# A change to a kernel

A Trainium2 kernel in raw Bass. Each change is traced through the code before it is run; then its result is given, and at the end why.

## The inputs

From the reference program:

~~~python
D_MODEL = 1024
BATCH = 1
SEQ = 256
DEPTH = 1
EPS = 1e-6
CHUNK = 64
GLA_HEADS = 4
GLA_DK = 128
GLA_DV = 256
GLA_QK = GLA_HEADS * GLA_DK
GLA_V = GLA_HEADS * GLA_DV
GLA_GATE_RANK = 16
GLA_GATE_TEMP = 16.0
RET_HEADS = 4
RET_DK = 256
RET_DV = 512
RET_QK = RET_HEADS * RET_DK
RET_V = RET_HEADS * RET_DV
ROPE_BASE = 10000.0
IN_SPLITS = (GLA_QK, GLA_QK, GLA_V, GLA_V, GLA_GATE_RANK, RET_QK, RET_QK, RET_V, RET_V, D_MODEL, D_MODEL)
D_IN = sum(IN_SPLITS)
N_GROUPS = 4
EXPERTS_PER_GROUP = 8
N_EXPERTS = N_GROUPS * EXPERTS_PER_GROUP
TOP_K_IN_GROUP = 2
EXPERT_HIDDEN = 512
EXPERT_BLOCK = 128
DEPTH_2 = 2
N_MIXERS = 2
N_HGRN_LAYERS = (DEPTH_2 + 1) // 2
N_MLA_LAYERS = DEPTH_2 // 2
RMS_EPS = 1e-6
HGRN_EXPAND = 128
HGRN_HEADS = D_MODEL // HGRN_EXPAND
HGRN_VDIM = D_MODEL // HGRN_HEADS
HGRN_CHUNK = 64
MLA_HEADS = D_MODEL // 128
MLA_NOPE = 128
MLA_ROPE = 64
MLA_QK_HEAD = MLA_NOPE + MLA_ROPE
MLA_V_HEAD = 128
MLA_Q_LORA = D_MODEL // 4
ROPE_THETA = 10000.0
def setup_inputs(seed=0):
    out = dict(first_inputs(seed))
    for name, value in second_inputs(seed + 1).items():
        if name != "x":
            out[name + "_2"] = value
    return out
def setup_inputs(seed=0):
    import zlib
    import numpy as np
    out = dict(_drawn_inputs(seed))
    spreads = {}
    factors = {'gla_norm_w': 2.866,
     'router_group_b': 2.753,
     'router_expert_b': 3.168,
     'norm_mix_2': 3.07,
     'norm_ffn_2': 2.961,
     'hgrn_out_norm_2': 4.305,
     'mla_q_a_norm_2': 8.0,
     'mla_kv_a_norm_2': 8.0,
     'mla_q_norm_2': 8.0,
     'mla_k_norm_2': 8.0,
     'ffn_conv_b_2': 5.889}
    for name, (base, spread) in spreads.items():
        noise = np.random.default_rng([zlib.crc32(name.encode()), seed]).standard_normal(out[name].shape)
        drawn = base * np.exp(spread * noise) if base else spread * noise
        out[name] = __import__('jax').numpy.asarray(drawn.astype(out[name].dtype))
    for name, factor in factors.items():
        out[name] = (out[name] * factor).astype(out[name].dtype)
    return out
~~~

## The kernel

This version passes the check below. Parts that the changes do not touch are left out, as marked.

~~~python
from contextlib import ExitStack
import numpy as np
import concourse.bass as bass
from concourse import mybir
F32 = mybir.dt.float32
F32R = mybir.dt.float32r
I32 = mybir.dt.int32
U32 = mybir.dt.uint32
U8 = mybir.dt.uint8
ALU = mybir.AluOpType
ACT = mybir.ActivationFunctionType
AX = mybir.AxisListType
P = 128
T = 256
D = 1024
EPS = 1e-6
# ... lines 17 to 24 left out
FT = 22
# ... lines 26 to 45 left out
    def inc(self, *key, by=1):
        self.n += by
        self.value[key] = self.n
        return self.sem, by
    def mark(self, *key):
        self.value[key] = self.n
    def got(self, *key):
        return self.sem, self.value.get(key)
class Engine:
    def __init__(self, engine):
        self.engine, self.passed = engine, {}
    def wait_ge(self, sem, value):
        if self.passed.get(sem.name, 0) < value:
            self.passed[sem.name] = value
            self.engine.wait_ge(sem, value)
# ... lines 61 to 76 left out
        self.tensor_reduce, self.reciprocal, self.memset = engine.tensor_reduce, engine.reciprocal, engine.memset
# ... lines 78 to 95 left out
    def wait_ge(self, sem, value):
        pass
    def then_inc(self, sem, value):
        return self
# ... lines 100 to 104 left out
        self.ap, self.taken = ap, []
# ... lines 106 to 120 left out
        before, fallback, after = build(quiet, quiet, quiet, quiet, quiet)
# ... lines 122 to 127 left out
        before, fallback, after = build(*engines)
# ... lines 129 to 137 left out
def layout(nc, io, out, new, banks_ps):
# ... lines 139 to 154 left out
    H = fixed.new([P, 2, D], F32, "H")
    xh_at = fixed.place
    XH, XL = fixed.new([P, 8, T], F32R, "XH"), fixed.new([P, 8, T], F32R, "XL")
# ... lines 158 to 164 left out
    st, epst, warmed, lbt = fixed.new([P, 64], F32, "st"), fixed.new([P, 1], F32, "eps"), fixed.new([P, 1], F32, "warmed"), fixed.new([P, 4, 8], F32, "lbt")
# ... lines 166 to 173 left out
    def PR(name, i, n=1):
        return prm[:, PCOL[name] + i:PCOL[name] + i + n]
    ident = C("ident")
# ... lines 177 to 254 left out
    def hi_of(u):
        x, y = units[u][1].shape[1], units[u][1].shape[2]
        return hi[slot_of(u)][:, 0:x * y].rearrange("p (x y) -> p x y", y=y)
    def lo_of(u):
        x, y = units[u][1].shape[1], units[u][1].shape[2]
        return lo[slot_of(u)][:, 0:x * y].rearrange("p (x y) -> p x y", y=y)
# ... lines 261 to 368 left out
    xs5 = at(oh_at, [P, 2, D], F32, "xs5")
    cc, cn = at(oh_at + 8192, [P, 2, 512], F32, "cc"), at(oh_at + 12288, [P, 2, 512], F32, "cn")
    kr, krot = m.new([P, 2, 64]), m.new([P, 2, 64])
    CH, CL = m.new([P, 4, T], F32R), m.new([P, 4, T], F32R)
    qn = at(m.place, [P, 8, T], F32, "qn")
    Kt, Qt, Vt = m.new([P, 2, 8, 192]), m.new([P, 2, 8, 192]), m.new([P, 2, 8, P])
# ... lines 375 to 378 left out
    junk, cs2 = [m.new([P, 256]) for _ in range(4)], m.new([P, 16])
    ms, ss, rr = m.new([P, 48]), m.new([P, 2, 2, 8]), m.new([P, 2, 2, 8])
    RAW = [new(f"raw{i}_landed") for i in range(2)]
    WH, WL, WU = new("w_hi_made"), new("w_lo_made"), new("w_unit_used")
# ... lines 383 to 385 left out
    NORM = Trio(new, "norm")
    MIX, GLA, RET, ANG, LB = (Trio(new, n) for n in ("mix", "gla", "ret", "angles", "lower_bound"))
    ROUTE, MOE, FALL = Trio(new, "route"), Trio(new, "experts"), Trio(new, "fallback")
# ... lines 389 to 391 left out
    FF, ML = [Trio(new, f"ffn{l}") for l in range(2)], Trio(new, "mla")
    LAST = Trio(new, "last_norm")
    def build(pe, dve, act, sp, pool):
        bank = [Bank(b) for b in banks_ps]
        b_ = [b.ap for b in bank]
# ... lines 397 to 407 left out
        def act_split(upto):
            while at_hi[0] < min(upto, len(units)):
                u = at_hi[0]
                at_hi[0] += 1
                t, v = units[u]
                act.wait_ge(*RAW[t % 2].got(t))
                if u >= N1 + 6 or 4 <= u < N1:
                    act.wait_ge(*WU.got(u - (4 if u < N1 else 6)))
                elif u >= N1 + 4:
                    act.wait_ge(*MOE.pe.got("dn", NE - 1, 1))
                elif u >= N1:
                    act.wait_ge(*MOE.pe.got(*w_used(slot_end[W_HI[(u - N1) // 2]])))
                act.activation(hi_of(u), v, ACT.Copy).then_inc(*WH.inc(u))
        def dve_split(upto):
            while at_lo[0] < min(upto, len(units)):
                u = at_lo[0]
                at_lo[0] += 1
                t, v = units[u]
                dve.wait_ge(*RAW[t % 2].got(t))
                dve.wait_ge(*WH.got(u))
                if N1 <= u < N1 + 4:
                    dve.wait_ge(*MOE.pe.got(*w_used(slot_end[W_LO[(u - N1) // 2]])))
                dve.tensor_tensor(lo_of(u), v, hi_of(u), ALU.subtract).then_inc(*WL.inc(u))
        def act_tile(u, n, ahead, sides=(), half=False):
# ... lines 432 to 436 left out
        def dve_tile(u, n, ahead, sides=(), half=False):
# ... lines 438 to 442 left out
        def act_wide(u, ahead, sides=()):
            act_split(u + 2 + ahead)
            step(*sides)
            step(*sides)
        def dve_wide(u, ahead, sides=()):
            dve_split(u + 2 + ahead)
            step(*sides)
            step(*sides)
        def re_unit(t, i):
            return 2 * (t - i % 2) + 1 + i % 2
        def three(dst, wh, wl, xh, xl, weights_move, start, stop):
            if weights_move:
                first, second, third = (xh, wh), (xl, wh), (xh, wl)
            else:
                first, second, third = (wh, xh), (wh, xl), (wl, xh)
            pe.matmul(dst, first[0], first[1], start=start, stop=False)
            pe.matmul(dst, second[0], second[1], start=False, stop=False)
            return pe.matmul(dst, third[0], third[1], start=False, stop=stop)
        def pe_tile(u, n, b, kt, xh, xl, ready, taken, sides=(), half=False):
# ... lines 462 to 477 left out
        def pe_wide(u, b, kt, n, xh, xl, ready, taken, sides=()):
            for s, key in bank[b].taken:
                pe.wait_ge(*s.got(*key))
            hk = kt // 2
            for t in range(2):
                for k in range(kt):
                    uu = u + k // hk
                    pe.wait_ge(*WH.got(uu))
                    pe.wait_ge(*WL.got(uu))
                    for s, key in ready(k):
                        pe.wait_ge(*s.got(*key))
                    done = three(b_[b][:, t * n:(t + 1) * n], hi_of(uu)[:, k % hk, :], lo_of(uu)[:, k % hk, :],
                                 xh[:, k, t * P:(t + 1) * P], xl[:, k, t * P:(t + 1) * P], True, k == 0, k == kt - 1)
                    if t == 1 and k == hk - 1:
                        done.then_inc(*WU.inc(u))
                if t == 1:
                    done.then_inc(*WU.inc(u + 1))
                step(*sides)
            bank[b].taken = taken
# ... lines 497 to 503 left out
        def act_norm(i, xs, wname, w0, after, between=None):
            S = NORM
            for s, key in after:
                act.wait_ge(*s.got(*key))
            act.activation(xs[:, 0, :], H[:, 0, :], ACT.Square, accum_out=st[:, 16:17]).then_inc(*S.act.inc(i, "sq"))
            act.wait_ge(*S.act.got(i, "sq"))
            act.wait_ge(*S.dve.got(i, "sq"))
            act.wait_ge(*EPSV.got("eps"))
            act.activation(st[:, 32:34], st[:, 16:18], ACT.Sqrt, bias=epst[:, 0:1], scale=1.0 / D).then_inc(*S.act.inc(i, "root"))
            act.wait_ge(*S.dve.got(i, "rstd"))
            act_norm_out(i, xs, H, wname, w0, between)
# ... lines 515 to 527 left out
        def dve_norm(i, xs, wname, w0, after, between=None):
            S = NORM
            for s, key in after:
                dve.wait_ge(*s.got(*key))
            dve.scalar_tensor_tensor(xs[:, 1, :], H[:, 1, :], 1.0, H[:, 1, :], ALU.mult, ALU.mult,
                                     accum_out=st[:, 17:18]).then_inc(*S.dve.inc(i, "sq"))
            dve.wait_ge(*S.act.got(i, "root"))
            dve.reciprocal(st[:, 0:2], st[:, 32:34]).then_inc(*S.dve.inc(i, "rstd"))
            dve.wait_ge(*S.dve.got(i, "rstd"))
            dve_norm_out(i, xs, H, wname, w0, between)
# ... lines 538 to 551 left out
        def pe_norm(i, xs):
            pe.wait_ge(*LD["cst"].got())
            for kk in range(0, 8, 2):
                b = bank[kk // 2]
                for s, key in b.taken:
                    pe.wait_ge(*s.got(*key))
                pe.wait_ge(*NORM.dve.got(i, "x", kk // 2))
                pe.wait_ge(*NORM.act.got(i, "x", kk // 2))
                for j in range(2):
                    for t in range(2):
                        k = kk + j
                        done = pe.transpose(b.ap[:, j * T + t * P:j * T + t * P + P], xs[:, t, k * P:(k + 1) * P], ident)
                done.then_inc(*NORM.pe.inc(i, "t", kk))
                b.taken = [(NORM.act, (i, "h", kk + 1)), (NORM.dve, (i, "l", kk + 1))]
# ... lines 566 to 595 left out
        def act_piece(i, p, wname, w0):
            act.wait_ge(*NORM.pe.got(i, "t", 2 * p))
            for j in range(2):
                k = 2 * p + j
                act.activation(XH[:, k, :], b_[4 + p][:, j * T:(j + 1) * T], ACT.Copy,
                               scale=PR(wname, w0 + k)).then_inc(*NORM.act.inc(i, "h", k))
# ... lines 602 to 626 left out
        def normed(i):
            return lambda k: [(NORM.act, (i, "h", k)), (NORM.dve, (i, "l", k))]
# ... lines 629 to 785 left out
        def act_rstd(X, n, src, sq, width, row, b, after, hold=()):
# ... lines 787 to 841 left out
        def act_gla():
# ... lines 843 to 845 left out
            for hp in range(2):
                act.wait_ge(*X.pe.got("gate", hp))
                for j in range(2):
                    h = 2 * hp + j
                    act.activation(gE[:, h * T:(h + 1) * T], b_[4 + hp][:, j * T:(j + 1) * T], ACT.Abs,
                                   bias=PR("gk_bias", h)).then_inc(*X.act.inc("abs", h))
# ... lines 852 to 1143 left out
        def act_mixer():
# ... lines 1145 to 1150 left out
            def keep(t, dst, func, name, i, scale=1.0):
                act.wait_ge(*WU.got(2 * t))
                act.activation(dst[:, 2 * i:2 * i + 2, :], b_[t % 4][:, :].rearrange("p (j n) -> p j n", j=2), func,
                               scale=scale).then_inc(*MIX.act.inc(name, i))
# ... lines 1155 to 1172 left out
            for i in range(8):
                act_wide(2 * t - 1, 2, sides)
                act.wait_ge(*WU.got(2 * t))
                for t_ in range(2):
                    act.activation(rv[:, t_, 256 * i:256 * i + 256], b_[t % 4][:, t_ * 256:t_ * 256 + 256], ACT.Copy,
                                   accum_out=vm[:, t_, i:i + 1]).then_inc(*MIX.act.inc("rv", i, t_))
# ... lines 1179 to 1210 left out
        def dve_mixer():
# ... lines 1212 to 1273 left out
            for i in range(4):
# ... lines 1275 to 1277 left out
                for c in range(256 // n):
                    hs = H[:, :, 256 * i + n * c:256 * i + n * c + n]
# ... lines 1280 to 1332 left out
        def act_squares(i, blocks):
            act.wait_ge(*MIX.dve.got("H", i))
            for t in blocks:
                act.activation(squared[:, 2 * i + t, :], H[:, t, 256 * i:256 * i + 256], ACT.Square,
                               accum_out=st[:, 40 + 4 * t + i:41 + 4 * t + i]).then_inc(*ROUTE.act.inc("sq", i, t))
# ... lines 1338 to 1340 left out
        def act_route():
            R = ROUTE.act
# ... lines 1343 to 1349 left out
            for q in range(2):
                for t in range(2):
                    part = slice(512 * q, 512 * q + 512)
                    act.activation(uP[:, t, part].rearrange("t (four p) -> t four p", four=4),
                                   H[:, t, part].rearrange("t (p four) -> t four p", four=4), ACT.Copy,
                                   scale=st[:, t:t + 1]).then_inc(*R.inc("uP", q, t))
# ... lines 1356 to 1369 left out
        def dve_route():
            R = ROUTE.dve
            dve.wait_ge(*R.got("g8"))
            dve.wait_ge(*MIX.dve.got("H", 3))
            dve.scalar_tensor_tensor(squared7[:, :], H[:, 1, 768:1024], 1.0, H[:, 1, 768:1024], ALU.mult, ALU.mult,
                                     accum_out=st[:, 47:48]).then_inc(*R.inc("sq"))
            dve.wait_ge(*R.got("sq"))
            dve.wait_ge(*ROUTE.act.got("sq", 3, 0))
            dve.tensor_reduce(st[:, 48:50], st[:, 40:48].rearrange("p (t i) -> p t i", t=2), AX.X, ALU.add).then_inc(*R.inc("sum"))
# ... lines 1379 to 1458 left out
        def act_gather(r, half):
# ... lines 1460 to 1462 left out
            for j in range(4):
                d = 4 * half + j
                act.activation(xg[r % 2][:, d, :], b_[x_bank[r, half]][:, 64 * j:64 * j + 64], ACT.Copy,
                               scale=PR("norm_ffn_x", d)).then_inc(*MOE.act.inc("x", r, d))
# ... lines 1467 to 1590 left out
        def dve_experts():
# ... lines 1592 to 1615 left out
            def combine(p_, last=None):
                for t_ in range(2):
                    for j in range(2):
                        n = 2 * t_ + j
                        hs = H[:, t_, 512 * j:512 * j + 512]
# ... lines 1621 to 1623 left out
                        dve.tensor_tensor(hs, hs, b_[c_bank(p_, n)][:, :], ALU.add).then_inc(*M.dve.inc("H", p_, n))
# ... lines 1625 to 1651 left out
        def sp_fallback():
            F = FALL
# ... lines 1654 to 1668 left out
        def pe_fallback():
            F = FALL
# ... lines 1671 to 1702 left out
        def act_fallback():
            F = FALL
# ... lines 1705 to 1719 left out
        def dve_fallback():
            F = FALL
# ... lines 1722 to 1725 left out
            for e in range(NE):
# ... lines 1727 to 1731 left out
                for n in range(4):
                    hs = H[:, n // 2, n % 2 * 512:n % 2 * 512 + 512]
# ... lines 1734 to 1739 left out
        def act_last_norm():
            S = LAST
            act_split(N1 + 1)
            def squares(x, src, t, j, col):
                act.activation(xs3[:, t, 512 * j:512 * j + 512], src[:, t, 512 * j:512 * j + 512], ACT.Square,
                               accum_out=st[:, col:col + 1]).then_inc(*S.act.inc(x, t, j))
# ... lines 1746 to 1759 left out
            dve.tensor_scalar(st[:, 26:28], st[:, 24:26], EPS / D, EPS * EPS, ALU.mult, ALU.add).then_inc(*S.dve.inc("eps"))
            dve.wait_ge(*S.act.got("g", 1, 1))
            dve.tensor_tensor(st[:, 30:32], st[:, 8:12:2], st[:, 9:12:2], ALU.add).then_inc(*S.dve.inc("sum"))
# ... lines 1763 to 1766 left out
        def act_first_out():
# ... lines 1768 to 1772 left out
            for t in range(2):
                act.wait_ge(*NORM.dve.got(3, "x", 3))
                act.activation(H[:, t, :], gained[:, t, :], ACT.Copy, scale=st[:, 4 + t:5 + t]).then_inc(*S.act.inc("H", t))
        def dve_first_out():
            S = LAST
            dve.wait_ge(*S.act.got("rootH"))
            dve.reciprocal(st[:, 4:6], st[:, 36:38]).then_inc(*S.dve.inc("rH"))
        def unit2(t):
            return N1 + 2 * t
        AHEAD = 4
# ... lines 1783 to 1788 left out
        def pool_after():
            pool.wait_ge(*NORM.dve.got(3, "l", 7))
# ... lines 1791 to 1793 left out
        def sp_after():
# ... lines 1795 to 1804 left out
            sp.wait_ge(*FF[1].dve.got("H", 1, 1))
            sp.dma_start(out.rearrange("b (t p) d -> p (b t) d", p=P), H[:, :, :]).then_inc(*LD["out"].inc(by=16))
            sp.wait_ge(*LD["out"].got())
        def pe_hgrn_heads(a):
            X, h0, part = HS[a], 4 * a, slice(4 * a * T, (4 * a + 4) * T)
# ... lines 1810 to 1825 left out
        def act_hgrn_heads(a):
            X, h0, part = HS[a], 4 * a, slice(4 * a * T, (4 * a + 4) * T)
# ... lines 1828 to 1830 left out
            for h in range(h0, h0 + 4):
                act.activation(E_[:, h * T:(h + 1) * T], k_[:, h, :], ACT.Ln, scale=lbt[:, 3, h:h + 1],
                               bias=lbt[:, 2, h:h + 1]).then_inc(*X.act.inc("ln", h - h0))
# ... lines 1834 to 1839 left out
            act.activation(g_[:, h0:h0 + 4, :], g_[:, h0:h0 + 4, :], ACT.Silu).then_inc(*X.act.inc("silu"))
            yield
            for h in range(4):
                act.wait_ge(*X.dve.got("scaled", h))
                act.activation(OH2[:, h0 + h, :], o_[:, h0 + h, :], ACT.Copy).then_inc(*X.act.inc("OH", h))
            yield
        def dve_hgrn_heads(a):
            X, h0, part = HS[a], 4 * a, slice(4 * a * T, (4 * a + 4) * T)
# ... lines 1848 to 1850 left out
            for h in range(h0, h0 + 4):
                dve.tensor_scalar(k_[:, h, :], k_[:, h, :], lbt[:, 1, h:h + 1], lbt[:, 3, h:h + 1], ALU.mult,
                                  ALU.add).then_inc(*X.dve.inc("k", h - h0))
# ... lines 1854 to 1870 left out
            for h in range(5):
# ... lines 1872 to 1876 left out
                if h:
                    g = h - 1
                    dve.wait_ge(*X.act.got("OH", g))
                    dve.tensor_tensor(OL2[:, h0 + g, :], o_[:, h0 + g, :], OH2[:, h0 + g, :], ALU.subtract).then_inc(*X.dve.inc("OL", g))
# ... lines 1881 to 1892 left out
        def dve_result(n, unit, made, w0):
            for i in range(4):
# ... lines 1895 to 1897 left out
                dve.wait_ge(*WU.got(unit(i) + 1))
                hs = H[:, :, 256 * i:256 * i + 256]
                dve.tensor_tensor(hs, hs, b_[i].rearrange("p (t n) -> p t n", t=2), ALU.add).then_inc(*made.inc("H", i))
# ... lines 1901 to 1921 left out
        def act_hgrn():
# ... lines 1923 to 1928 left out
            def keep(t, dst, func, name, j):
                act.wait_ge(*WU.got(unit2(t) + 1))
# ... lines 1931 to 1935 left out
            for i in range(4):
                act_wide(unit2(8 + i), AHEAD, sides)
                act.wait_ge(*WU.got(unit2(8 + i) + 1))
                act.activation(v_[:, :, 256 * i:256 * i + 256], b_[i].rearrange("p (t n) -> p t n", t=2),
                               ACT.Copy).then_inc(*HG.act.inc("v", i))
# ... lines 1941 to 1987 left out
        def ffn_tile(l, name, j):
            t = 20 if l == 0 else 20 + 33 + 11
            n = 3 * j - (1 if j else 0) + (0 if name == "g" else 1 if name == "u" else 2)
            if name == "d":
                n = 3 * j + 4 if j < FT // 2 - 1 else 3 * FT // 2 - 1
            return t + n
        def pe_ffn(l, made):
            F, x = FF[l], normed(4 + 2 * l)
            def first():
# ... lines 1997 to 2001 left out
                for part in (range(6), range(6, 8)):
                    for j in range(2):
                        pe.wait_ge(*WH.got(u + j))
                        pe.wait_ge(*WL.got(u + j))
                        for k in part:
                            for s, key in x(k):
                                pe.wait_ge(*s.got(*key))
                            done = three(b_[2 * j][:, 0:T], hi_of(u + j)[:, k, :], lo_of(u + j)[:, k, :], XH[:, k, :], XL[:, k, :],
                                         False, k == 0, k == 7)
                        if k == 7:
                            done.then_inc(*WU.inc(u + j))
# ... lines 2013 to 2016 left out
            def down(j, final):
                r, u = j % 2, unit2(ffn_tile(l, "d", j))
# ... lines 2019 to 2027 left out
                for k, t, c in order:
                    pe.wait_ge(*WH.got(u + k))
                    pe.wait_ge(*WL.got(u + k))
                    done = three(b_[4 + 2 * t + c][:, :], hi_of(u + k)[:, 0, 512 * c:512 * c + 512], lo_of(u + k)[:, 0, 512 * c:512 * c + 512],
                                 DH[r][:, k, t * P:t * P + P], DL[r][:, k, t * P:t * P + P], True, j == 0 and k == 0, final and k == 1)
                    if (t, c) == (1, 1):
# ... lines 2034 to 2039 stand in the diff
                if j:
                    pe_tile(unit2(ffn_tile(l, "g", j)), 2, 2 * j % 4, 8, XH, XL, x, [(F.dve, ("us", "g", j))])
                else:
                    first()
                pe_tile(unit2(ffn_tile(l, "u", j)), 2, (2 * j + 1) % 4, 8, XH, XL, x, [(F.dve, ("us", "u", j))])
                if j:
                    down(j - 1, False)
            down(FT // 2 - 1, True)
        def act_ffn(l, sides):
            F = FF[l]
            def bias_and_last_tap(name, j, dst, m0):
                act.wait_ge(*F.dve.got("us", name, j))
                for h in range(2):
                    act.activation(dst[:, h, :], us[name == "u"][:, h, :], ACT.Identity,
                                   bias=PR("conv_b", 44 * l + m0 + h), scale=PR("conv_w", 132 * l + 88 + m0 + h)).then_inc(*F.act.inc(name, j, h))
            for j in range(FT // 2):
                r = j % 2
                u = unit2(ffn_tile(l, "g", j))
                act_split(u + 8)
# ... lines 2059 to 2062 left out
                act_split(u + 9)
# ... lines 2064 to 2071 left out
                if j >= 2:
                    act.wait_ge(*WU.got(unit2(ffn_tile(l, "d", j - 2)) + 1))
                act.activation(DH[r][:, :, :], hd[r][:, :, :], ACT.Copy).then_inc(*F.act.inc("DH", j))
            act_warm(ACT.Sqrt)
            act_split(unit2(ffn_tile(l, "d", FT // 2 - 1)) + 2 + AHEAD)
        def dve_ffn(l, sides):
            F = FF[l]
            def scaled(name, j):
                dve.wait_ge(*WU.got(unit2(ffn_tile(l, name, j)) + 1))
                dve.wait_ge(*NORM.dve.got(4 + 2 * l, "rsb"))
# ... lines 2082 to 2089 left out
            def other_taps(name, j, dst, m0):
                dve.wait_ge(*F.act.got(name, j, 1))
                for h in range(2):
                    y, x, c = dst[:, h, :], us[name == "u"][:, h, :], 132 * l + m0 + h
                    dve.scalar_tensor_tensor(y[:, 1:T], x[:, 0:T - 1], PR("conv_w", c + 44), y[:, 1:T], ALU.mult,
                                             ALU.add).then_inc(*F.dve.inc(name + "1", j, h))
                    dve.wait_ge(*F.dve.got(name + "1", j, h))
                    dve.scalar_tensor_tensor(y[:, 2:T], x[:, 0:T - 2], PR("conv_w", c), y[:, 2:T], ALU.mult,
                                             ALU.add).then_inc(*F.dve.inc(name, j, h))
            for j in range(FT // 2):
                r = j % 2
                u = unit2(ffn_tile(l, "g", j))
                dve_split(u + 7)
                step(*sides)
                scaled("g", j)
                dve_split(u + 8)
                other_taps("g", j, Y[0][r], 2 * j)
                dve_split(u + 9)
                step(*sides)
                scaled("u", j)
                dve_split(u + 10)
                other_taps("u", j, Y[1][r], FT + 2 * j)
                dve.wait_ge(*F.act.got("silu", j))
                dve.wait_ge(*F.dve.got("u", j, 1))
                dve.tensor_tensor(hd[r][:, :, :], hd[r][:, :, :], Y[1][r][:, :, :], ALU.mult).then_inc(*F.dve.inc("m", j))
# ... lines 2115 to 2150 stand in the diff
                    for t in range(2):
                        b = bank[up_bank(name, i, c, t)]
                        for s, key in b.taken:
                            pe.wait_ge(*s.got(*key))
                        pe.wait_ge(*X.dve.got("CL", j, 1))
                        for k in range(2):
                            pe.wait_ge(*WH.got(u + k))
                            pe.wait_ge(*WL.got(u + k))
                            done = three(b.ap[:, 0:n], hi_of(u + k)[:, 0, c * n:(c + 1) * n], lo_of(u + k)[:, 0, c * n:(c + 1) * n],
                                         CH[:, 2 * j + k, t * P:t * P + P], CL[:, 2 * j + k, t * P:t * P + P], True, k == 0, k == 1)
                            if k == 0 and (c, t) == (1, 1):
                                done.then_inc(*WU.inc(u))
                        done.then_inc(*(WU.inc(u + 1) if (c, t) == (1, 1) else X.pe.inc("up", name, i, c, t)))
                        b.taken = [(X.act, ("v" if name == "k" else "q", i, c, t))]
            def turn_k(h):
# ... lines 2166 to 2169 left out
                for t in range(2):
                    pe.transpose(b.ap[:, t * P:t * P + P], Kt[:, t, h, 0:P], ident)
                for t in range(2):
                    done = pe.transpose(b.ap[0:64, T + t * P:T + t * P + P], Kt[:, t, h, P:192], ident)
                done.then_inc(*X.pe.inc("kT", h))
                b.taken = [(X.act, ("kq", h))]
            def turn_q(h):
# ... lines 2177 to 2179 left out
                pe.wait_ge(*X.dve.got("rope", "q", h // 4, 1))
# ... lines 2181 to 2197 left out
            def turn_p(h):
# ... lines 2199 to 2202 left out
                for j in range(3):
                    done = pe.transpose(b.ap[:, j * P:(j + 1) * P], ps[h % 3][:, j * P:(j + 1) * P], ident)
                done.then_inc(*X.pe.inc("pT", h))
                b.taken = [(X.act, ("pt", h))]
            def attend(h):
                b, p3 = bank[6 + h % 2], pt[h % 2]
                for s, key in b.taken:
                    pe.wait_ge(*s.got(*key))
                pe.wait_ge(*X.act.got("pt", h))
                pe.wait_ge(*X.act.got("v", 1, 1, 1))
# ... lines 2213 to 2222 stand in the diff
                turn_k(h)
            up("q", 1, 0, 384)
            for h in range(4, 8):
# ... lines 2226 to 2237 left out
            for i in range(4):
                pe_wide(unit2(O_TILE + i), i, 8, 256, OH3, OL3, heads, [(X.dve, ("H", i))], turns)
        def sq_latent(j, t):
# ... lines 2241 to 2293 stand in the diff
                               scale=1.0 / 192).then_inc(*X.act.inc("qroot", i))
            def turn_k(h):
                act.wait_ge(*X.pe.got("kT", h))
                b = b_[4 + h % 4]
                act.activation(kn[:, h, :], b[:, 0:T], ACT.Copy, scale=PR("k_nope", 0)).then_inc(*X.act.inc("kn", h))
                act.activation(kq[:, h, :], b[0:64, T:2 * T], ACT.Copy).then_inc(*X.act.inc("kq", h))
            def turn_q(h):
                act.wait_ge(*X.pe.got("qT", h))
                act.activation(qn[:, h, :], b_[h % 2][:, 0:T], ACT.Copy, scale=PR("q_nope", 0)).then_inc(*X.act.inc("qn", h))
            def turn_p(h):
# ... lines 2304 to 2306 left out
                act.activation(pt[h % 2][:, :, :], b_[4 + h % 2][:, 0:384].rearrange("p (j i) -> p j i", j=3),
                               ACT.Copy).then_inc(*X.act.inc("pt", h))
            def score(h):
                mx = 4 * h
                for i, (a, z) in enumerate(((0, P), (P, 384))):
                    act.wait_ge(*X.dve.got("-max", h, i))
                    act.activation(ps[h % 3][:, a:z], ps[h % 3][:, a:z], ACT.Exp, bias=ms[:, mx + i:mx + i + 1],
                                   accum_out=ms[:, mx + 2 + i:mx + 3 + i]).then_inc(*X.act.inc("exp", h, i))
# ... lines 2315 to 2336 stand in the diff
                if h < 8:
                    turn_q(h)
                if 3 <= h < 11:
# ... lines 2340 to 2375 stand in the diff
                a = [y[:, :, 0:nh, :] for y in ra]
                for j in range(4):
                    dve.tensor_tensor(a[j], (x1, x2, x2, x1)[j], b(j), ALU.mult).then_inc(*X.dve.inc("part", name, i, j))
                dve.wait_ge(*X.dve.got("part", name, i, 3))
# ... lines 2380 to 2386 stand in the diff
                        for h in range(2):
                            hh = 4 * i + 2 * c + h
                            sum_sq(sq_heads("k", i, c, t) + h, Kt[:, t, hh, 0:P], ss[:, 1, t, hh:hh + 1])
            def k_scale(i):
                hs = slice(4 * i, 4 * i + 4)
                sr = cs2[:, 4:6].rearrange("p (t o) -> p t o", o=1).to_broadcast([P, 2, 4])
                dve.wait_ge(*X.dve.got("sq", sq_heads("k", i, 1, 1) + 1))
                dve.tensor_tensor(ss[:, 1, :, hs], ss[:, 1, :, hs], sr, ALU.add).then_inc(*X.dve.inc("ksum", i))
                dve.wait_ge(*X.act.got("kroot", i))
                dve.reciprocal(ss[:, 1, :, hs], rr[:, 1, :, hs]).then_inc(*X.dve.inc("krstd", i))
                dve.wait_ge(*X.dve.got("krstd", i))
                r4 = ss[:, 1, :, hs].rearrange("p t (h o) -> p t h o", o=1)
                dve.tensor_tensor(Kt[:, :, hs, 0:P], Kt[:, :, hs, 0:P], r4.to_broadcast([P, 2, 4, P]), ALU.mult).then_inc(*X.dve.inc("knope", i))
                kb = krot[:, :, :].rearrange("p t (o n) -> p t o n", o=1).to_broadcast([P, 2, 4, 64])
# ... lines 2401 to 2407 stand in the diff
                        for h in range(2):
                            hh = 4 * i + 2 * c + h
                            sum_sq(sq_heads("q", i, c, t) + h, Qt[:, t, hh, :], ss[:, 0, t, hh:hh + 1])
            def q_scale(i):
                hs = slice(4 * i, 4 * i + 4)
                x = Qt[:, :, hs, P:192]
                dve.wait_ge(*X.dve.got("sq", sq_heads("q", i, 1, 1) + 1))
                rope(x, 0, x, 4, "q", i)
                dve.wait_ge(*X.act.got("qroot", i))
                dve.reciprocal(ss[:, 0, :, hs], rr[:, 0, :, hs]).then_inc(*X.dve.inc("qrstd", i))
                dve.wait_ge(*X.dve.got("qrstd", i))
                dve.tensor_scalar(ss[:, 0, :, hs], ss[:, 0, :, hs], float(192.0 ** -0.5), None, ALU.mult).then_inc(*X.dve.inc("qscale", i))
# ... lines 2420 to 2422 left out
            def score(h):
# ... lines 2424 to 2435 left out
                dve.reciprocal(ms[:, mx:mx + 2], ms[:, mx + 2:mx + 4]).then_inc(*X.dve.inc("1/sum", h))
                dve.wait_ge(*X.dve.got("1/sum", h))
                for i, (a, z) in enumerate(parts):
                    dve.tensor_scalar(s[:, a:z], s[:, a:z], ms[:, mx + i:mx + i + 1], None, ALU.mult).then_inc(*X.dve.inc("p", h, i))
# ... lines 2440 to 2470 stand in the diff
            sp_before()
            pool_before()
# ... lines 2473 to 2489 left out
        def after():
# ... lines 2491 to 2495 left out
            pe_mla()
            pe_ffn(1, ML.dve)
# ... lines 2498 to 2510 stand in the diff
       "expert_w_down", "hgrn_w_in_2", "hgrn_w_out_2", "mla_w_in_2", "mla_w_q_up_2", "mla_w_kv_up_2", "mla_w_out_2",
       "ffn_w_up_2", "ffn_w_down_2"]
def constants():
    p = np.arange(P)
    c = {}
    c["ident"] = np.eye(P)
# ... lines 2517 to 2574 left out
~~~

## The check

Each version is built for the chip and then run in the instruction-level simulator with its race detector on. The run must end, and the outputs must be finite and agree with the reference within bounds. A version can fail by a data race, a semaphore race, a deadlock, NaN or inf, wrong values, a read of memory that it has not written, or a refusal by the build. The simulator fills memory that was never written with NaN and refuses most reads of bytes that still belong to an earlier tile.

## Change 1, to the kernel above

~~~diff
--- before.py
+++ after.py
@@ -2034,6 +2034,8 @@
                         done.then_inc(*WU.inc(u + k))
                     elif final and k == 1:
                         done.then_inc(*F.pe.inc("sum", t, c))
+                        if l == 0 and (t, c) == (1, 0):
+                            pe_block(0, 0)
                 for n in range(4):
                     bank[4 + n].taken = [(F.dve, ("H", n // 2, n % 2))]
             for j in range(FT // 2):
@@ -2115,36 +2117,67 @@
                 dve.wait_ge(*F.act.got("DH", j))
                 dve.tensor_tensor(DL[r][:, :, :], hd[r][:, :, :], DH[r][:, :, :], ALU.subtract).then_inc(*F.dve.inc("DL", j))
             dve_split(unit2(ffn_tile(l, "d", FT // 2 - 1)) + 2 + AHEAD)
-            for t in range(2):
-                for c in range(2):
-                    hs = H[:, t, 512 * c:512 * c + 512]
-                    dve.wait_ge(*(WU.got(unit2(ffn_tile(l, "d", FT // 2 - 1)) + 1) if (t, c) == (1, 1) else F.pe.got("sum", t, c)))
-                    dve.tensor_tensor(hs, hs, b_[4 + 2 * t + c][:, :], ALU.add).then_inc(*F.dve.inc("H", t, c))
+        def dve_ffn_result(l, t, c):
+            hs = H[:, t, 512 * c:512 * c + 512]
+            dve.wait_ge(*(WU.got(unit2(ffn_tile(l, "d", FT // 2 - 1)) + 1) if (t, c) == (1, 1) else FF[l].pe.got("sum", t, c)))
+            dve.tensor_tensor(hs, hs, b_[4 + 2 * t + c][:, :], ALU.add).then_inc(*FF[l].dve.inc("H", t, c))
+        BLOCK_BANK = {(0, 0): 3, (0, 1): 4, (1, 0): 5, (1, 1): 6}
+        def pe_block(t, c):
+            b = bank[BLOCK_BANK[t, c]]
+            for s, key in b.taken:
+                pe.wait_ge(*s.got(*key))
+            pe.wait_ge(*FF[0].dve.got("H", t, c))
+            for j in range(4):
+                k = 4 * c + j
+                done = pe.transpose(b.ap[:, j * P:(j + 1) * P], H[:, t, k * P:(k + 1) * P], ident)
+            done.then_inc(*NORM.pe.inc(5, "t", t, c))
+            b.taken = [(NORM.act, (5, "h", t, 4 * c + 3)), (NORM.dve, (5, "l", t, 4 * c + 3))]
+        def act_block(t, c):
+            act.wait_ge(*NORM.pe.got(5, "t", t, c))
+            for j in range(4):
+                k = 4 * c + j
+                act.activation(XH[:, k, t * P:(t + 1) * P], b_[BLOCK_BANK[t, c]][:, j * P:(j + 1) * P], ACT.Copy,
+                               scale=PR("norm_mix_2", 8 + k)).then_inc(*NORM.act.inc(5, "h", t, k))
+        def dve_block(t, c):
+            for j in range(4):
+                k = 4 * c + j
+                dve.wait_ge(*NORM.act.got(5, "h", t, k | 1))
+                dve.scalar_tensor_tensor(XL[:, k, t * P:(t + 1) * P], b_[BLOCK_BANK[t, c]][:, j * P:(j + 1) * P], PR("norm_mix_2", 8 + k),
+                                         XH[:, k, t * P:(t + 1) * P], ALU.mult, ALU.subtract).then_inc(*NORM.dve.inc(5, "l", t, k))
         MT = 53
         C_TILE, K_TILE, Q_TILE, O_TILE = {1: MT, 2: MT + 1, 0: MT + 2}, (MT + 3, MT + 4), (MT + 5, MT + 6), MT + 7
         C_WIDTH, C_BANK = (256, 256, 64), {1: 0, 2: 1, 0: 2}
         c_dst = (cc[:, :, 0:256], cc[:, :, 256:512], kr[:, :, :])
-        T_BANK = {1: 3, 0: 0}
+        T_BANK = {1: 3, 0: 7}
         UP_BANK = {("k", 0): 0, ("k", 1): 1, ("q", 0): 1, ("q", 1): 1}
         def up_bank(name, i, c, t):
             return (UP_BANK[name, i] + 2 * c + t) % 4
         def pe_mla():
-            X, x = ML, normed(5)
-            pe_norm(5, xs5)
+            X = ML
+            def latent(j, t):
+                u, n, b = unit2(C_TILE[j]), C_WIDTH[j], bank[C_BANK[j]]
+                for s, key in b.taken if t == 0 else []:
+                    pe.wait_ge(*s.got(*key))
+                for k in range(8):
+                    pe.wait_ge(*WH.got(u + k // 4))
+                    pe.wait_ge(*WL.got(u + k // 4))
+                    pe.wait_ge(*NORM.act.got(5, "h", t, k))
+                    pe.wait_ge(*NORM.dve.got(5, "l", t, k))
+                    done = three(b.ap[:, t * n:(t + 1) * n], hi_of(u + k // 4)[:, k % 4, :], lo_of(u + k // 4)[:, k % 4, :],
+                                 XH[:, k, t * P:(t + 1) * P], XL[:, k, t * P:(t + 1) * P], True, k == 0, k == 7)
+                    if t == 1 and k % 4 == 3:
+                        done.then_inc(*WU.inc(u + k // 4))
+                b.taken = [(X.act, ("c", j))]
             def turn_latent(j):
                 b = bank[T_BANK[j]]
                 for s, key in b.taken:
                     pe.wait_ge(*s.got(*key))
-                pe.wait_ge(*X.dve.got("cn", j))
-                pe.wait_ge(*X.act.got("cn", j))
+                pe.wait_ge(*X.act.got("c", j))
                 for k in range(2):
                     for t in range(2):
-                        done = pe.transpose(b.ap[:, k * T + t * P:k * T + t * P + P], cn[:, t, 256 * j + k * P:256 * j + (k + 1) * P], ident)
+                        done = pe.transpose(b.ap[:, k * T + t * P:k * T + t * P + P], cc[:, t, 256 * j + k * P:256 * j + (k + 1) * P], ident)
                 done.then_inc(*X.pe.inc("cT", j))
                 b.taken = [(X.dve, ("CL", j, 1))]
-            def turn_kv():
-                turn_latent(1)
-                yield
             def up(name, i, j, n):
                 u = unit2((K_TILE if name == "k" else Q_TILE)[i])
                 for c in range(2):
@@ -2213,10 +2246,18 @@
                 pe.matmul(b.ap[:, 0:T], Vt[:, 0, h, :], p3[:, 0:2, :].rearrange("p a i -> p (a i)"), start=True, stop=False)
                 pe.matmul(b.ap[:, P:T], Vt[:, 1, h, :], p3[:, 2, :], start=False, stop=True).then_inc(*X.pe.inc("attend", h))
                 b.taken = [(X.act, ("OH", h)), (X.dve, ("OL", h))]
-            for j in (1, 2, 0):
-                pe_wide(unit2(C_TILE[j]), C_BANK[j], 8, C_WIDTH[j], XH, XL, x, [(X.act, ("c", j))], [turn_kv()] if j == 0 else [])
+            pe_block(0, 1)
+            latent(1, 0)
+            pe_block(1, 0)
+            pe_block(1, 1)
+            latent(2, 0)
+            latent(1, 1)
+            latent(0, 0)
+            latent(0, 1)
+            turn_latent(1)
+            latent(2, 1)
+            turn_latent(0)
             up("k", 0, 1, 512)
-            turn_latent(0)
             up("k", 1, 1, 512)
             up("q", 0, 0, 384)
             for h in range(4):
@@ -2241,53 +2282,45 @@
             return {1: 0, 2: 2, 0: 4}[j] + t
         def sq_heads(name, i, c, t):
             return 6 + 16 * (name == "q") + 8 * i + 4 * c + 2 * t
-        def act_mla(after):
+        def act_mla():
             X = ML
-            act_norm(5, xs5, "norm_mix_2", 8, after)
-            def latent(j, sides=()):
+            def latent(j):
                 u, n = unit2(C_TILE[j]), C_WIDTH[j]
-                act_wide(u, AHEAD, sides)
                 act.wait_ge(*WU.got(u + 1))
                 act.activation(c_dst[j], b_[C_BANK[j]][:, 0:2 * n].rearrange("p (t n) -> p t n", t=2), ACT.Copy).then_inc(*X.act.inc("c", j))
-            def latent_norm(j):
-                act.wait_ge(*X.dve.got("sq", sq_latent(j, 1)))
-                act.activation(cs2[:, 8 + 2 * j:10 + 2 * j], cs2[:, 2 * j:2 * j + 2], ACT.Sqrt, bias=epst[:, 0:1],
-                               scale=1.0 / 256).then_inc(*X.act.inc("croot", j))
-                act.wait_ge(*X.dve.got("crstd", j))
-                act.activation(cn[:, 1, 256 * j:256 * j + 256], cc[:, 1, 256 * j:256 * j + 256], ACT.Copy,
-                               scale=cs2[:, 13 + 2 * j:14 + 2 * j]).then_inc(*X.act.inc("cn", j))
+            def rope_latent():
+                act.wait_ge(*X.dve.got("r"))
+                act.wait_ge(*WU.got(unit2(C_TILE[2]) + 1))
+                for t in range(2):
+                    act.activation(kr[:, t, :], b_[C_BANK[2]][:, 64 * t:64 * t + 64], ACT.Copy, scale=st[:, 52 + t:53 + t]).then_inc(*X.act.inc("c", 2))
             def turn_latent(j):
                 act.wait_ge(*X.pe.got("cT", j))
                 for k in range(2):
                     act.activation(CH[:, 2 * j + k, :], b_[T_BANK[j]][:, k * T:(k + 1) * T], ACT.Copy,
                                    scale=PR(("q_a", "kv_a")[j], k)).then_inc(*X.act.inc("CH", j, k))
-            def turn_kv():
-                turn_latent(1)
-                yield
             def up_done(name, i, c, t):
                 if (c, t) == (1, 1):
                     return WU.got(unit2((K_TILE if name == "k" else Q_TILE)[i]) + 1)
                 return X.pe.got("up", name, i, c, t)
             def k_up(i):
-                act_split(unit2(K_TILE[i]) + 2 + AHEAD)
                 for c in range(2):
                     for t in range(2):
                         b4, h0 = b_[up_bank("k", i, c, t)][:, :].rearrange("p (h d) -> p h d", h=2), 4 * i + 2 * c
                         act.wait_ge(*up_done("k", i, c, t))
-                        act.activation(Kt[:, t, h0:h0 + 2, 0:P], b4[:, :, 0:P], ACT.Copy).then_inc(*X.act.inc("k", i, c, t))
-                        act.activation(Vt[:, t, h0:h0 + 2, :], b4[:, :, P:2 * P], ACT.Copy).then_inc(*X.act.inc("v", i, c, t))
+                        act.wait_ge(*X.dve.got("crstd"))
+                        act.activation(Kt[:, t, h0:h0 + 2, 0:P], b4[:, :, 0:P], ACT.Copy, scale=cs2[:, 14 + t:15 + t]).then_inc(*X.act.inc("k", i, c, t))
+                        act.activation(Vt[:, t, h0:h0 + 2, :], b4[:, :, P:2 * P], ACT.Copy, scale=cs2[:, 14 + t:15 + t]).then_inc(*X.act.inc("v", i, c, t))
             def k_scale(i):
                 act.wait_ge(*X.dve.got("ksum", i))
                 act.activation(rr[:, 1, :, 4 * i:4 * i + 4], ss[:, 1, :, 4 * i:4 * i + 4], ACT.Sqrt, bias=epst[:, 0:1],
                                scale=1.0 / 192).then_inc(*X.act.inc("kroot", i))
             def q_up(i):
-                act_split(unit2(Q_TILE[i]) + 2 + AHEAD)
                 for c in range(2):
                     for t in range(2):
                         act.wait_ge(*up_done("q", i, c, t))
                         h0 = 4 * i + 2 * c
                         act.activation(Qt[:, t, h0:h0 + 2, :], b_[up_bank("q", i, c, t)][:, 0:384].rearrange("p (h d) -> p h d", h=2),
-                                       ACT.Copy).then_inc(*X.act.inc("q", i, c, t))
+                                       ACT.Copy, scale=cs2[:, 12 + t:13 + t]).then_inc(*X.act.inc("q", i, c, t))
             def q_scale(i):
                 act.wait_ge(*X.dve.got("sq", sq_heads("q", i, 1, 1) + 1))
                 act.activation(rr[:, 0, :, 4 * i:4 * i + 4], ss[:, 0, :, 4 * i:4 * i + 4], ACT.Sqrt, bias=epst[:, 0:1],
@@ -2315,22 +2348,35 @@
             def attend(h):
                 act.wait_ge(*X.pe.got("attend", h))
                 act.activation(OH3[:, h, :], b_[6 + h % 2][:, 0:T], ACT.Copy).then_inc(*X.act.inc("OH", h))
+            act_block(0, 0)
+            act_block(0, 1)
+            act_split(unit2(C_TILE[0]) + 2)
+            act_block(1, 0)
+            act_block(1, 1)
+            for t in range(2):
+                act.activation(xs5[:, t, :], H[:, t, :], ACT.Square, accum_out=st[:, 40 + t:41 + t]).then_inc(*X.act.inc("sqH", t))
+            act.wait_ge(*X.act.got("sqH", 1))
+            act.activation(st[:, 50:52], st[:, 40:42], ACT.Sqrt, bias=epst[:, 0:1], scale=1.0 / D).then_inc(*X.act.inc("root"))
             latent(1)
-            latent(2)
-            latent_norm(1)
-            latent(0, [turn_kv()])
-            latent_norm(0)
+            act_split(unit2(K_TILE[0]) + 2)
+            latent(0)
+            turn_latent(1)
+            act.wait_ge(*X.dve.got("cmean", 0))
+            act.activation(cs2[:, 8:12], cs2[:, 8:12], ACT.Sqrt).then_inc(*X.act.inc("croot"))
+            rope_latent()
+            turn_latent(0)
+            act_split(unit2(K_TILE[1]) + 2)
             k_up(0)
-            turn_latent(0)
+            act_split(unit2(Q_TILE[0]) + 2)
             k_scale(0)
             k_up(1)
+            act_split(unit2(Q_TILE[1]) + 2)
             k_scale(1)
             q_up(0)
-            q_scale(0)
             for h in range(4):
                 turn_k(h)
             q_up(1)
-            q_scale(1)
+            q_scale(0)
             for h in range(4, 8):
                 turn_k(h)
             for h in range(12):
@@ -2340,36 +2386,34 @@
                     turn_p(h - 3)
                 if 1 <= h < 9:
                     score(h - 1)
+                if h == 2:
+                    q_scale(1)
                 if h >= 4:
                     attend(h - 4)
+                    if h < 8:
+                        act_split(unit2(O_TILE) + h - 3)
             act_result(6, lambda i: unit2(O_TILE + i), ML.dve, 8)
-        def dve_mla(after):
+        def dve_mla():
             X = ML
-            dve_norm(5, xs5, "norm_mix_2", 8, after)
             def sum_sq(n, src, acc):
                 if n >= 4:
                     dve.wait_ge(*X.dve.got("sq", n - 4))
                 dve.scalar_tensor_tensor(junk[n % 4][:, 0:src.shape[-1]], src, 1.0, src, ALU.mult, ALU.mult,
                                          accum_out=acc).then_inc(*X.dve.inc("sq", n))
-            def latent(j, sides=()):
-                dve_wide(unit2(C_TILE[j]), AHEAD, sides)
+            def latent(j):
                 dve.wait_ge(*X.act.got("c", j))
                 for t in range(2):
                     sum_sq(sq_latent(j, t), c_dst[j][:, t, :], cs2[:, 2 * j + t:2 * j + t + 1])
-            def latent_norm(j):
-                dve.wait_ge(*X.act.got("croot", j))
-                dve.reciprocal(cs2[:, 12 + 2 * j:14 + 2 * j], cs2[:, 8 + 2 * j:10 + 2 * j]).then_inc(*X.dve.inc("crstd", j))
-                dve.wait_ge(*X.dve.got("crstd", j))
-                dve.tensor_scalar(cn[:, 0, 256 * j:256 * j + 256], cc[:, 0, 256 * j:256 * j + 256], cs2[:, 12 + 2 * j:13 + 2 * j], None,
-                                  ALU.mult).then_inc(*X.dve.inc("cn", j))
+            def latent_mean(j):
+                dve.wait_ge(*X.dve.got("sq", sq_latent(j, 1)))
+                dve.wait_ge(*X.dve.got("eps"))
+                dve.scalar_tensor_tensor(cs2[:, 8 + 2 * j:10 + 2 * j], cs2[:, 2 * j:2 * j + 2], 1.0 / 256, st[:, 54:56], ALU.mult,
+                                         ALU.add).then_inc(*X.dve.inc("cmean", j))
             def turn_latent(j):
                 dve.wait_ge(*X.act.got("CH", j, 1))
                 for k in range(2):
                     dve.scalar_tensor_tensor(CL[:, 2 * j + k, :], b_[T_BANK[j]][:, k * T:(k + 1) * T], PR(("q_a", "kv_a")[j], k),
                                              CH[:, 2 * j + k, :], ALU.mult, ALU.subtract).then_inc(*X.dve.inc("CL", j, k))
-            def turn_kv():
-                turn_latent(1)
-                yield
             def rope(x, n, dst, nh, name, i):
                 b = lambda j: trigs[:, n, j, :, :].rearrange("p t (o n) -> p t o n", o=1).to_broadcast([P, 2, nh, 32])
                 x1, x2 = x[:, :, :, 0:32], x[:, :, :, 32:64]
@@ -2380,7 +2424,6 @@
                 dve.tensor_tensor(dst[:, :, :, 0:32], a[0], a[1], ALU.subtract).then_inc(*X.dve.inc("rope", name, i, 0))
                 dve.tensor_tensor(dst[:, :, :, 32:64], a[2], a[3], ALU.add).then_inc(*X.dve.inc("rope", name, i, 1))
             def k_up(i):
-                dve_split(unit2(K_TILE[i]) + 2 + AHEAD)
                 for c in range(2):
                     for t in range(2):
                         dve.wait_ge(*X.act.got("k", i, c, t))
@@ -2401,7 +2444,6 @@
                 dve.wait_ge(*X.dve.got("rope", "k", 0, 1))
                 dve.tensor_tensor(Kt[:, :, hs, P:192], kb, r4.to_broadcast([P, 2, 4, 64]), ALU.mult).then_inc(*X.dve.inc("k", i))
             def q_up(i):
-                dve_split(unit2(Q_TILE[i]) + 2 + AHEAD)
                 for c in range(2):
                     for t in range(2):
                         dve.wait_ge(*X.act.got("q", i, c, t))
@@ -2440,31 +2482,54 @@
             def attend(h):
                 dve.wait_ge(*X.act.got("OH", h))
                 dve.tensor_tensor(OL3[:, h, :], b_[6 + h % 2][:, 0:T], OH3[:, h, :], ALU.subtract).then_inc(*X.dve.inc("OL", h))
+            for t, c in ((0, 0), (0, 1), (1, 0)):
+                dve_ffn_result(0, t, c)
+            dve_block(0, 0)
+            dve_ffn_result(0, 1, 1)
+            dve_block(0, 1)
+            dve_split(unit2(C_TILE[0]) + 2)
+            dve_block(1, 0)
+            dve_block(1, 1)
+            dve.wait_ge(*X.act.got("sqH", 1))
+            dve.tensor_scalar(st[:, 54:56], st[:, 40:42], EPS / D, EPS * EPS, ALU.mult, ALU.add).then_inc(*X.dve.inc("eps"))
+            dve.wait_ge(*X.act.got("root"))
+            dve.reciprocal(st[:, 52:54], st[:, 50:52]).then_inc(*X.dve.inc("r"))
             latent(1)
+            latent_mean(1)
+            dve_split(unit2(K_TILE[0]) + 2)
+            latent(0)
+            latent_mean(0)
+            turn_latent(1)
+            dve.wait_ge(*X.act.got("croot"))
+            dve.reciprocal(cs2[:, 12:16], cs2[:, 8:12]).then_inc(*X.dve.inc("crstd"))
             latent(2)
-            latent_norm(1)
+            turn_latent(0)
             dve.wait_ge(*ANG2.dve.got("trig", 1, 3))
             rope(kr[:, :, :].rearrange("p t (o n) -> p t o n", o=1), 1, krot[:, :, :].rearrange("p t (o n) -> p t o n", o=1), 1, "k", 0)
-            latent(0, [turn_kv()])
-            latent_norm(0)
+            dve_split(unit2(K_TILE[1]) + 2)
             k_up(0)
-            turn_latent(0)
+            dve_split(unit2(Q_TILE[0]) + 2)
             k_scale(0)
             k_up(1)
+            dve_split(unit2(Q_TILE[1]) + 2)
             k_scale(1)
             q_up(0)
             dve.wait_ge(*X.dve.got("rope", "k", 0, 1))
             q_scale(0)
-            q_up(1)
-            dve.wait_ge(*X.dve.got("rope", "q", 0, 1))
-            q_scale(1)
             for h in range(12):
                 if h < 8:
                     turn_q(h)
                 if 1 <= h < 9:
                     score(h - 1)
+                if h == 1:
+                    q_up(1)
+                    dve.wait_ge(*X.dve.got("rope", "q", 0, 1))
+                if h == 2:
+                    q_scale(1)
                 if h >= 4:
                     attend(h - 4)
+                    if h < 8:
+                        dve_split(unit2(O_TILE) + h - 3)
             dve_result(6, lambda i: unit2(O_TILE + i), ML.dve, 8)
         rest_ = {}
         def before():
@@ -2498,13 +2563,16 @@
             next(rest_["act"])
             act_hgrn()
             act_ffn(0, [act_angles2()])
-            act_mla([(FF[0].dve, ("H", 1, 1))])
+            act_mla()
             act_ffn(1, [])
             next(rest_["dve"])
             dve_hgrn()
             dve_ffn(0, [dve_angles2()])
-            dve_mla([(FF[0].dve, ("H", 1, 1))])
+            dve_mla()
             dve_ffn(1, [])
+            for t in range(2):
+                for c in range(2):
+                    dve_ffn_result(1, t, c)
         return before, fallback, after
     return build
 INS = ["x", "positions", "w_in", "gla_gk_up", "w_branch_gla", "w_branch_ret", "w_out", "expert_w_gate", "expert_w_up",
~~~

### Trace

1. Hunks in order.
- `down`: for l == 0, `pe_block(0, 0)` is issued after the final (1, 0) matmuls.
- The FFN residual add moves into `dve_ffn_result`. New `pe_block`, `act_block`, `dve_block` transpose raw H into banks 3, 4, 5, 6 and write XH, XL per token half, with NORM keys (5, ·, t, ·). `T_BANK[0]` goes from 0 to 7.
- `pe_mla`: `pe_norm(5)` is removed, `latent(j, t)` replaces `pe_wide`, and `turn_latent` transposes `cc` in place of `cn`.
- PE order: blocks, latents, both turns, then `up`.
- `act_mla`: `act_norm` is removed. New are `rope_latent` (kr scaled by `st[:, 52:54]`), `cs2[:, 12:16]` as scale in `k_up` and `q_up`, Squares of H into `xs5` and `st[:, 40:42]`, and Sqrt into `st[:, 50:52]` and `cs2[:, 8:12]`. Splits move.
- `dve_mla`: `dve_norm` is removed. New are `latent_mean`, `st[:, 54:56]` and `st[:, 52:54]`. `q_up(1)` and `q_scale(1)` move into the head loop.
- `after`: the `after` arguments are dropped, and `dve_ffn_result(1, ·)` is appended.

2. `pe_block(0, 0)` inside `down`. It waits on `FF[0].dve ("H", 0, 0)`. That add waits on `"sum", 0, 0`, which PE must issue earlier. The list `order` is left out (lines 2019 to 2027), so its position is not confirmed. Bank 3 was last used by `u` with j = 9, since (19 % 4) = 3, and the taken key ("us", "u", 9) is waited on. The j = 10 tiles use banks 0 and 1. Bank 3 is free.

3. Banks 4, 5, 6. Block (0, 1) writes bank 4, which held sum (0, 0). Its taken key is ("H", 0, 0), and the block also waits on ("H", 0, 1). Block (1, 0) writes bank 5 with taken ("H", 0, 1), and block (1, 1) writes bank 6 with taken ("H", 1, 0). Each overwrite follows the DVE read of the old sum. `turn_latent(0)` writes bank 7 with taken ("H", 1, 1), and `turn_latent(1)` writes bank 3 after (5, "h", 0, 3) and (5, "l", 0, 3). These close.

4. ACT and DVE on one block bank. The Trainium skill, PSUM — Partial Sum Buffer, states that two engines on the same bank and quadrant at once collide, reads against reads included, even at disjoint columns. `dve_block` waits on `(5, "h", t, k | 1)`. For c = 0 the trips k = 0, 1 wait on h 1, and k = 2, 3 wait on h 3. DVE may therefore read columns 0:256 of bank 3 while ACT still reads columns 256:512 for k = 2, 3. In the old layout k and k | 1 filled a whole bank, so `k | 1` meant the last ACT read. Now four k share a bank. Nothing orders these two read streams, so a bank conflict is possible in all four blocks.

5. The Squares of H. The removed `act_norm` waited on `after = (FF[0].dve, ("H", 1, 1))`. `act_block(1, 1)` waits on `NORM.pe (5, "t", 1, 1)`, which PE raises after waiting on ("H", 1, 1), the last of the four adds on one DVE semaphore. The read of H is covered by that chain. `xs5` lies at `oh_at` and was written by the Square before the change, also after ("H", 1, 1).

6. `xs5`, `cc`, `cn` addresses. `xs5` is 2·1024·4 = 8192 bytes from `oh_at`, and `cc` starts at `oh_at + 8192` with 4096 bytes. They are disjoint. `cn` is no longer read.

7. The st columns. `st[:, 40:42]` was last used by norm 4, long finished through the chain of waits. DVE waits on ("sqH", 1) before writing `st[:, 54:56]`, and on "root" before the reciprocal. `latent_mean` waits on "eps" and on the `sq` key. `rope_latent` waits on "r". Each read has its wait.

8. Arithmetic. With m = mean(H²), the true latent is r·cc with r² = 1/(m + eps). Its norm factor times r is 1/sqrt(mean(cc²) + eps·(m + eps)). `st[:, 54:56]` is sum·EPS/D + EPS², which equals eps·m + eps². The match is exact. Index j = 0 maps to `cs2[:, 8:10]` then 12:14 for q, and j = 1 maps to 10:12 then 14:16 for kv, as `q_up` and `k_up` read them. The up outputs have tokens on partitions, so the per-partition scale fits.

9. The cs2 chain. The in-place Sqrt waits on ("cmean", 0), which DVE issues after ("cmean", 1). The reciprocal waits on "croot". `k_up` waits on "crstd", and `q_up` comes later on ACT. `sum_sq` issue order is now 0, 1, 4, 5, 2, 3. Number 4 waits on 0 and 5 on 1. Numbers 2 and 3 use junk 2 and 3 with no earlier writer here, and 6 waits on 2. `k_scale` reads `cs2[:, 4:6]` after a later `sq` key. In `rope_latent` the key ("c", 2) is overwritten by the second increment, so waiters see both halves.

10. WU order. PE raises WU for tile 53 (j = 1), tile 55 (j = 0), then tile 54 (j = 2). Keys map to counts in PE order, so each wait is met by a definite matmul. `act_split(unit2(54) + 2)`, which is `unit2(K_TILE[0]) + 2` = tile 56, needs WU of u − 6, tile 53, raised in `latent(1, 1)`. The split for tile 57 needs tile 54 from `latent(2, 1)`, which precedes `up("k", 0)`. The first split covers tile 55 and needs tile 52, the last FFN tile. No cycle appears.

11. Up banks. `up("k", 0)` uses banks 0 to 3 with taken ("c", 1), ("c", 2), ("c", 0) and ("CL", 1, 1). Bank 0 is free after ACT's copy into `cc`. The `cc` transpose waits on ("c", j).

12. Late `q_scale(1)`. DVE at h == 1 waits on ACT `q_up(1)`, which is before ACT's loop. ACT at h == 2 waits on the `sq` keys from DVE's h == 1. DVE at h == 2 waits on ("qroot", 1), after `score(1)`. ACT's `turn_q(2)` needs PE's qT for head 2, which waits on ("rope", "q", 0, 1). PE `turn_q(4)` waits on ("rope", "q", 1, 1), raised before the qroot wait. PE's loop order and its remaining waits are left out (lines 2181 to 2197, 2226 to 2237). No cycle shows in the printed lines.

13. O splits. For h = 4 to 7 the limit is `unit2(O_TILE)` + 1 to + 4, needing WU of tiles 57 and 58, raised in `up`. Those precede the loop.

14. Weighing. The waits removed with the norms are replaced by chains, the arithmetic matches, and no printed cycle exists. The open fault is step 4: DVE's reads of a block bank for k = 4c, 4c + 1 are unordered against ACT's reads for 4c + 2, 4c + 3 in the same bank. It is first met in bank 3 at block (0, 0). The forecast is a PSUM bank conflict, with a pass as the main alternative should the overlap of two readers go unflagged.

Verdict before the run: it fails with a data race (chance of passing: 42 in 100).

### Result

The version failed with a data race.

~~~text
PsumBankConflict: PSUM bank conflict (core 0): DVE READ(bank3) and the earlier Activation READ(bank3) both use PSUM bank 3, partitions 0-31, and nothing orders them: the earlier instruction is Activation instruction #823 and engine DVE is only synchronized with Activation instructions through #821.
Prior Instruction I-18419 : ACT Activation out=[dt.float32r@XH_2_50_set+768:[[2048, 128], [1, 128]]] in=[dt.float32@bank3_set+384:[[512, 128], [1, 128]], 0, dt.float32@prm_14_62_set+35:[[897, 128], [1, 1]], 0] func=ActivationFunctionType.Copy  update:S[norm_act]++1
Current Instruction I-20070 : DVE TensorScalarPtr wait:S[norm_act]>=41 out=[dt.float32r@XL_3_51_set:[[2048, 128], [1, 128]]] in=[dt.float32@bank3_set:[[512, 128], [1, 128]], dt.float32@prm_14_62_set+32:[[897, 128], [1, 1]], dt.float32r@XH_2_50_set:[[2048, 128], [1, 128]]] op0=AluOpType.mult reverse0=False op1=AluOpType.subtract reverse1=False apply_transpose=False is_tensor_scalar_addr=False is_scalar_tensor_tensor=True is_tensor_tensor_scan=False negate_second_output=False  update:S[norm_dve]++1
~~~

## Trying a fix

Step 4 found this fault. The DVE read of bank3 at column 0 waits for norm_act 41, that is Activation #821 (k = 1), while Activation #823 (offset 384, k = 3) still reads bank3. The wait in `dve_block` has to name the block's last read, `4 * c + 3`, which covers all four blocks.

~~~diff
--- before.py
+++ after.py
@@ -2142,5 +2142,5 @@
             for j in range(4):
                 k = 4 * c + j
-                dve.wait_ge(*NORM.act.got(5, "h", t, k | 1))
+                dve.wait_ge(*NORM.act.got(5, "h", t, 4 * c + 3))
                 dve.scalar_tensor_tensor(XL[:, k, t * P:(t + 1) * P], b_[BLOCK_BANK[t, c]][:, j * P:(j + 1) * P], PR("norm_mix_2", 8 + k),
                                          XH[:, k, t * P:(t + 1) * P], ALU.mult, ALU.subtract).then_inc(*NORM.dve.inc(5, "l", t, k))
~~~

With the wait on `(5, "h", t, 4 * c + 3)`, every DVE read of a block bank follows all four ACT reads of it. ACT waits for no DVE step inside a block, so no cycle arises. What remains is a second fault hidden behind the first, for instance in the `act_split` and `dve_split` order or in left-out lines such as `order`; the printed chains close. Chance of passing: 77 in 100.

The patched version passed the check.

The run confirms that waiting on `4 * c + 3` removes the conflict, and no second fault showed in the simulator; the patched version was not run on a chip. The patch cures the fault. It gives up only the overlap of DVE's reads with ACT's last two in a block's bank, which was the fault itself. The one line serves all four blocks, though only bank 3's conflict was reported.

## Why change 1 failed

The rule comes from the Trainium skill, PSUM — Partial Sum Buffer: two engines must not access one bank and quadrant at once, even when both read and the columns are disjoint. Before the change, a bank in `pe_norm` held only kk and kk + 1, so the second activation was the bank's last. A chip can be harmed too: by that page, overlapping readers raise `PSUM_COLLISION` and mostly get wrong data.

The trace in hindsight. The forecast was right, and step 4 decided it. Step 1's PE order is false: `latent(1, 0)` comes before `pe_block(1, 0)`, and `turn_latent(1)` comes before `latent(2, 1)`. One statement in step 10 is also false: it equates `unit2(54) + 2` with `unit2(K_TILE[0]) + 2`, but `K_TILE[0]` is `MT + 3` = 56, so the call is `act_split(unit2(56) + 2)`. The step's conclusion, that tile 56 needs WU of tile 53, holds. Step 4's account of the old DVE wait rested on left-out lines, supported only by the two-k banks of `pe_norm`. Steps 2 and 12 rested on the left-out `order` list and PE loop, step 7 on "the chain of waits" unquoted. The result settles step 14's doubt: two readers of one bank are flagged. The patched version keeps the PE order, splits and arithmetic, so the simulator found no cycle or wrong value there.

To carry over. When a change packs more pieces into one PSUM bank, recheck the waits of every two engines that access it. No access of one, read or write, may overlap in time with an access of the other in the same bank and quadrant, whatever the columns. Where one engine follows the other through the bank, as here, its first read must wait for the other's last read there.
